# A change to a kernel

A Trainium2 kernel in Tile for eight cores. Each change is traced through the code before it is run; then its result is given, and at the end why.

## The inputs

From the reference program:

~~~python
D_MODEL = 1024
BATCH = 1
SEQ = 512
DEPTH = 1
CTX_LEN = 256
GRID_W = 64
W_R = 1280
H_R = 5
BW = W_R // H_R
LRU_C = 8.0
CONV_R = 4
CONV_R_LEFT = 2
W_G = 1024
H_G = 8
GC = W_G // H_G
CHUNK = 128
D_FF = 2816
N_MOD = 6
EPS = 1e-6
OFF_RX = 0
OFF_RG = OFF_RX + W_R
OFF_U = OFF_RG + W_R
OFF_V = OFF_U + W_G
OFF_GR = OFF_V + W_G
OFF_GG = OFF_GR + D_MODEL
N_IN = OFF_GG + D_MODEL
kernel_name = "hybrid_rglru_gmlp_convffn_diffusion_block"
_first_inputs = setup_float32
_narrow_inputs = setup_float32
~~~

The reference program's inputs, by name, type and shape, before any split over the cores:

~~~text
x: bfloat16 [1, 512, 1024]
c: bfloat16 [1, 1024]
ctx: bfloat16 [1, 256, 1024]
c_ctx: bfloat16 [1024]
w_mod: bfloat16 [1, 1024, 6144]
b_mod: bfloat16 [1, 6144]
g_norm1: bfloat16 [1, 1024]
w_in: bfloat16 [1, 1024, 6656]
conv_w: bfloat16 [1, 4, 1280]
conv_b: bfloat16 [1, 1280]
lru_lam: bfloat16 [1, 2, 1280]
lru_wa: bfloat16 [1, 2, 5, 256, 256]
lru_ba: bfloat16 [1, 2, 1280]
lru_wx: bfloat16 [1, 2, 5, 256, 256]
lru_bx: bfloat16 [1, 2, 1280]
g_v: bfloat16 [1, 1024]
w_s: bfloat16 [1, 8, 128, 128]
b_s: bfloat16 [1, 128, 8]
w_pr: bfloat16 [1, 1280, 1024]
w_pg: bfloat16 [1, 1024, 1024]
w_out: bfloat16 [1, 1024, 1024]
g_norm2: bfloat16 [1, 1024]
w_up: bfloat16 [1, 1024, 5632]
ffn_conv_w: bfloat16 [1, 3, 3, 2816]
ffn_conv_b: bfloat16 [1, 2816]
w_down: bfloat16 [1, 2816, 1024]
g_final: bfloat16 [1024]
~~~

## The kernel

This version passes the check below. Lines that stand in the diff are not repeated here, as marked.

~~~python
from concourse import mybir
import concourse.bass as bass
from concourse.masks import make_identity
BF = mybir.dt.bfloat16
F32 = mybir.dt.float32
AF = mybir.ActivationFunctionType
OP = mybir.AluOpType
ET = mybir.EngineType
GROUP = [list(range(8))]
HEAD_SRC = [0, 2, 4, 5, 7]
EPS = 1e-6
NLE = "natural_log_exp_and_others"
UORD = (0, 2, 1, 3)
def input_shard_spec():
    return {}
def kernel(tc, ins, outs):
    nc = tc.nc
    out = outs[0]
    V, S, G, T, SY = nc.vector, nc.scalar, nc.gpsimd, nc.tensor, nc.sync
    def send(dst, src, name, **kw):
        with tc.collective(replica_groups=GROUP, shared_outs=[dst], sems=1) as cc:
            (recv,) = cc.sems
            n = cc.remote_dma_broadcast_einops(dst, src, remote_sem=recv, **kw)
            cc.wait_inc(recv, n, acquire=[dst])
    with (tc.sbuf_pool(name="sb", bufs=1) as sb, tc.psum_pool(name="ps", bufs=1) as ps,
          tc.manual_schedule(engines={ET.SP, ET.Activation, ET.PE, ET.DVE, ET.Pool})):
# ... lines 27 to 39 stand in the diff
        ident = t([128, 128], BF, "ident")
        r8 = lambda v: v.rearrange("(k p) -> k p", p=128)
        S.dma_start(out=crow[0:8, :], in_=r8(ins["c"][0]))
        S.dma_start(out=crow[8:16, :], in_=r8(ins["c_ctx"]))
        S.dma_start(out=rows[0:48, :], in_=r8(ins["b_mod"][0]))
        S.dma_start(out=rows[48:56, :], in_=r8(ins["g_norm1"][0]))
        S.preload_act_table_set(NLE)
        def index(eng):
            p = eng.snap(eng.partition_id(), min_val=0, max_val=7)
            h = nc.s_assert_within(eng.snap((p * 5) >> 3), 0, 4, skip_runtime_bounds_check_because="core index is below 8")
            return p, h
        pid, head = index(SY)
        make_identity(nc, ident[:])
        pidg, headg = index(G)
        lrow = t([11, 256], BF, "lrow")
        frow = t([10, 352], BF, "frow")
        bsrow = t([1, 128], BF, "bsrow")
        wsq = t([128, 128], BF, "wsq")
        hs_ = bass.ds(headg * 256, 256)
        G.dma_start(out=lrow[0:4, :], in_=ins["conv_w"][0][:, hs_])
        G.dma_start(out=lrow[4:5, :], in_=ins["conv_b"][0:1, hs_])
        G.dma_start(out=lrow[5:7, :], in_=ins["lru_lam"][0][:, hs_])
        G.dma_start(out=lrow[7:9, :], in_=ins["lru_ba"][0][:, hs_])
        G.dma_start(out=lrow[9:11, :], in_=ins["lru_bx"][0][:, hs_])
        wmA = t([128, 8, 256], BF, "wmA", "W4")
        wmB = t([128, 8, 512], BF, "wmB", "W8")
        xc = t([128, 6, 1024], BF, "xc", "X12")
        xo = t([64, 1024], BF, "xo")
        wr = t([128, 8, 1024], BF, "wr", "W16")
        wa = t([128, 2, 2, 256], BF, "wa")
        wx = t([128, 2, 2, 256], BF, "wx")
        wpr = t([128, 10, 1024], BF, "wpr", "W20")
        wpg = t([128, 8, 1024], BF, "wpg", "P16")
        wmod = ins["w_mod"][0].rearrange("(k p) n -> p k n", p=128)
        win = ins["w_in"][0].rearrange("(k p) n -> p k n", p=128)
        for k in range(0, 8, 4):
            SY.dma_start(out=wmA[:, k:k + 4, :], in_=wmod[:, k:k + 4, bass.ds(pid * 256, 256)])
        for i in range(4):
            SY.dma_start(out=xc[:, 2 + i, :], in_=ins["x"][0][i * 128:(i + 1) * 128, :])
        onesb = t([128, 128], BF, "onesb")
# ... lines 80 to 85 stand in the diff
        for i in range(2):
            V.memset(pxp[i][:], 0.0)
        def warm(n, mov):
            p = bank("warm")
            for j in range(n):
                T.matmul(p[:], onesb[:], mov, start=(j == 0), stop=(j == n - 1))
        pc = bankb("pc")
        T.transpose(pc[:, 0:16], crow[:], ident[0:16, 0:16])
        e1 = t([128, 16], F32, "e1")
        S.activation(e1[:], pc[:, 0:16], AF.Exp, scale=-1.0)
        V.tensor_scalar(e1[:], e1[:], 1.0, None, OP.add)
        V.reciprocal(e1[:], e1[:])
        sc = t([128, 2, 8], BF, "sc")
        V.tensor_tensor(sc[:].rearrange("p a b -> p (a b)"), pc[:, 0:16], e1[:], OP.mult)
        def modcol(dst, w, blk, ncol):
            for k in range(8):
                T.matmul(dst, w[:, k, blk * 128:(blk + 1) * 128], sc[:, 0:ncol, k], start=(k == 0), stop=(k == 7))
        pm = bank("pm")
        for m in range(2):
            modcol(pm[:, 2 * m:2 * m + 2], wmA, m, 2)
        mA = t([128, 4], F32, "mA")
        V.tensor_copy(mA[:], pm[:, 0:4])
        V.tensor_copy(wr[:, 0, 0:1], mA[:, 0:1])
        gA = t([128, 16, 2], F32, "gA")
        send(gA[:].rearrange("p (r j) c -> p r (j c)", j=2), mA[:], "gA", repeat="R p f -> S p R f")
        prow = bankb("prow")
        T.transpose(prow[:, 0:56], rows[:], ident[0:56, 0:56])
        for i in range(2):
            T.transpose(prow[:, 64 + 12 * i:75 + 12 * i], lrow[:, i * 128:(i + 1) * 128], ident[0:11, 0:11])
        cols = t([128, 73], F32, "cols")
        lcol = t([128, 2, 12], F32, "lcol")
        warm(8, pxp[0][:, 0:512])
        G.dma_start(out=rows2[0:8, :], in_=r8(ins["g_norm2"][0]))
        G.dma_start(out=rows2[8:16, :], in_=r8(ins["g_final"]))
        G.dma_start(out=rows2[16:17, :], in_=ins["g_v"][0:1, bass.ds(pidg * 128, 128)])
        G.dma_start(out=frow[0:9, :], in_=ins["ffn_conv_w"][0].rearrange("a b c -> (a b) c")[:, bass.ds(pidg * 352, 352)])
        G.dma_start(out=frow[9:10, :], in_=ins["ffn_conv_b"][0:1, bass.ds(pidg * 352, 352)])
        G.dma_start(out=wsq[:], in_=ins["w_s"][0][bass.ds(pidg, 1)].rearrange("o a b -> (o a) b"))
        G.dma_start(out=bsrow[:], in_=ins["b_s"][0][:, bass.ds(pidg, 1)].rearrange("a o -> o a"), allow_slow_non_contiguous=True)
        gpad = [t([128, 10, 66], BF, f"gpad{i}") for i in range(3)]
        for i in range(3):
            G.memset(gpad[i][:], 0.0)
        for k in range(0, 8, 4):
            SY.dma_start(out=wr[:, k:k + 4, 0:256], in_=win[:, k:k + 4, bass.ds(head * 256, 256)])
        for i in range(2):
            SY.dma_start(out=xc[:, i, :], in_=ins["ctx"][0][i * 128:(i + 1) * 128, :])
        for k in range(0, 8, 4):
            SY.dma_start(out=wr[:, k:k + 4, 512:640], in_=win[:, k:k + 4, bass.ds(pid * 128 + 3584, 128)])
        for d in range(2):
            SY.dma_start(out=wa[:, d], in_=ins["lru_wa"][0][d, bass.ds(head, 1)].rearrange("o (k p) j -> p (o k) j", p=128))
            SY.dma_start(out=wx[:, d], in_=ins["lru_wx"][0][d, bass.ds(head, 1)].rearrange("o (k p) j -> p (o k) j", p=128))
        for k in range(0, 8, 4):
            SY.dma_start(out=wr[:, k:k + 4, 640:768], in_=win[:, k:k + 4, bass.ds(pid * 128 + 2560, 128)])
        SY.dma_start(out=xo[:], in_=ins["x"][0][bass.ds(pid * 64, 64), :])
        for k in range(0, 8, 4):
            SY.dma_start(out=wr[:, k:k + 4, 768:1024], in_=win[:, k:k + 4, bass.ds(pid * 256 + 4608, 256)])
        for k in range(0, 8, 4):
            SY.dma_start(out=wr[:, k:k + 4, 256:512], in_=win[:, k:k + 4, bass.ds(head * 256 + 1280, 256)])
        for k in range(0, 8, 2):
            SY.dma_start(out=wmB[:, k:k + 2, :], in_=wmod[:, k:k + 2, bass.ds(pid * 512 + 2048, 512)])
        for k in range(8):
            SY.dma_start(out=wpg[:, k, :], in_=ins["w_pg"][0][k * 128:(k + 1) * 128, :])
        for k in range(10):
            SY.dma_start(out=wpr[:, k, :], in_=ins["w_pr"][0][k * 128:(k + 1) * 128, :])
        ss = t([128, 6], F32, "ss")
        rs1 = t([128, 6], F32, "rs1")
        xs = t([128, 6, 1024], BF, "xs", "X16")
        def square(i, eng):
            if eng is S:
                S.activation(xs[:, i, :], xc[:, i, :], AF.Square, accum_out=ss[:, i:i + 1])
            else:
                V.scalar_tensor_tensor(xs[:, i, :], xc[:, i, :], 1.0, xc[:, i, :], OP.mult, OP.mult, accum_out=ss[:, i:i + 1])
        def rstd(i):
            s = slice(i, i + 2)
            S.activation(rs1[:, s], ss[:, s], AF.Ln, scale=1.0 / 1024, bias=epst[:])
            S.activation(rs1[:, s], rs1[:, s], AF.Exp, scale=-0.5)
        def scale(i):
            V.tensor_scalar(xs[:, i, :], xc[:, i, :], rs1[:, i:i + 1], None, OP.mult)
        square(2, S)
        square(3, V)
        rstd(2)
        square(4, S)
        V.tensor_copy(cols[:, 0:56], prow[:, 0:56])
        V.tensor_copy(lcol[:, :, 0:11], prow[:, 64:88].rearrange("p (a b) -> p a b", a=2)[:, :, 0:11])
        square(5, V)
        scale(2)
        scale(3)
        rstd(4)
        cdiag = t([128, 8, 128], BF, "cdiag")
        for j in range(4):
            for i in range(2):
                G.tensor_scalar(cdiag[:, 2 * j + i, :], ident[:], lcol[:, i, j:j + 1], None, OP.mult)
# ... lines 178 to 184 stand in the diff
        s1 = t([128, 2, 8], F32, "s1")
        V.tensor_tensor(gA[:], gA[:], cols[:, 0:16].unsqueeze(2).to_broadcast([128, 16, 2]), OP.add)
        for c in range(2):
            V.scalar_tensor_tensor(s1[:, c, :], gA[:, 8:16, c], 1.0, cols[:, 48:56], OP.add, OP.mult)
        def evac_x(k):
            dst, src = hT[:, k, 256:768], phx[k // 2][:, k % 2, :]
            if (k // 2) % 2 == 0:
                S.activation(dst, src, AF.Identity, scale=s1[:, 0, k:k + 1], bias=gA[:, k, 0:1])
            else:
                V.tensor_scalar(dst, src, s1[:, 0, k:k + 1], gA[:, k, 0:1], OP.mult, OP.add)
        square(0, S)
        KO = (0, 2, 1, 3, 4, 6, 5, 7)
        for k in KO:
            evac_x(k)
        square(1, V)
        rstd(0)
        scale(0)
        scale(1)
        prx = [bank(f"prx{i}") for i in range(2)]
        for n, k in enumerate(KO):
            for i in range(2):
                T.matmul(prx[i][:], wr[:, k, i * 128:(i + 1) * 128], hT[:, k, 256:768], start=(n == 0), stop=(n == 7))
        phc = [ps.tile([128, 4, 256], BF, name=f"phc{j}", tag="big", bufs=2) for j in range(2)]
        for i in range(2):
            for k in range(8):
                T.transpose(phc[k // 4][:, k % 4, i * 128:(i + 1) * 128], xs[:, i, k * 128:(k + 1) * 128], ident[:])
        S.copy(pxp[0][:, 261:773], prx[0][:])
        V.tensor_copy(pxp[1][:, 261:773], prx[1][:])
        for k in (0, 4, 1, 5, 2, 6, 3, 7):
            dst, src = hT[:, k, 0:256], phc[k // 4][:, k % 4, :]
            if k < 4:
                S.activation(dst, src, AF.Identity, scale=s1[:, 1, k:k + 1], bias=gA[:, k, 1:2])
            else:
                V.tensor_scalar(dst, src, s1[:, 1, k:k + 1], gA[:, k, 1:2], OP.mult, OP.add)
        xr = [t([128, 1024], BF, f"xr{i}") for i in range(2)]
        pcx = []
        for i in range(2):
            p = bank(f"pcx{i}")
# ... lines 223 to 229 stand in the diff
        sp = t([128, 2, 2], F32, "sp")
        ab = t([128, 2, 2], F32, "ab")
        S.activation(ab[:], lcol[:, :, 5:7], AF.Abs)
        S.activation(ab[:], ab[:], AF.Exp, scale=-1.0)
        S.activation(ab[:], ab[:], AF.Ln, bias=1.0)
        V.tensor_scalar(sp[:], lcol[:, :, 5:7], -1.0, 0.0, OP.mult, OP.max)
        V.tensor_tensor(sp[:], sp[:], ab[:], OP.add)
        V.tensor_scalar(sp[:], sp[:], -4.0, None, OP.mult)
        hb = t([128, 2, 4], F32, "hb")
# ... lines 239 to 298 stand in the diff
                pp[nm] = p = big("pg" + nm)
                for (o, a, n) in (((512, 256, 512),) if d == 0 else ((0, 256, 512),)):
                    for k in range(2):
                        T.matmul(p[:, o:o + n], w[:, d, k, i * 128:(i + 1) * 128], xr[k][:, a:a + n], start=(k == 0), stop=(k == 1))
            for nm, w in (("r", wa), ("i", wx)):
                p = pp[nm]
                full = p[:, 256:1024] if d == 0 else p[:, 0:768]
                for (o, a, n) in (((256, 0, 256),) if d == 0 else ((512, 768, 256),)):
                    for k in range(2):
                        T.matmul(p[:, o:o + n], w[:, d, k, i * 128:(i + 1) * 128], xr[k][:, a:a + n], start=(k == 0), stop=(k == 1))
                if nm == "r":
                    S.activation(aall[:, u, :], full, AF.Tanh, scale=0.5, bias=hb[:, i, d:d + 1])
                else:
                    gi[u] = t([128, 768], BF, f"gi{u}")
# ... lines 313 to 398 stand in the diff
        wup = t([128, 8, 2, 352], BF, "wup", "X12")
        wu = ins["w_up"][0].rearrange("(k p) (g n) -> p k g n", p=128, g=2)
        for k in range(0, 8, 2):
            for g in range(2):
                SY.dma_start(out=wup[:, k:k + 2, g, :], in_=wu[:, k:k + 2, g, bass.ds(pid * 352, 352)])
        for k in range(8):
            SY.dma_start(out=wout[:, k, :], in_=ins["w_out"][0][k * 128:(k + 1) * 128, :])
        wd0 = t([128, 8, 1024], BF, "wd0", "W16")
        wd1 = t([128, 6, 1024], BF, "wd1", "W12")
        wd2 = t([128, 6, 1024], BF, "wd2", "A12")
        wd3 = t([128, 4, 1024], BF, "wd3", "W8")
        wdt = {}
        for r in range(8):
            wdt[0, r] = wd0[:, r, :]
            wdt[1, r] = wd1[:, r, :] if r < 6 else wd3[:, r - 6, :]
            wdt[2, r] = wd2[:, r, :] if r < 6 else wd3[:, r - 4, :]
        def loaddown(i):
            n = 128 if i < 2 else 96
            for r in range(8):
                SY.dma_start(out=wdt[i, r][0:n, :], in_=ins["w_down"][0][r * 352 + i * 128:r * 352 + i * 128 + n, :])
        def hold(i, src):
# ... lines 420 to 447 stand in the diff
                bb = 4 * h + b
                for k in range(8):
                    T.matmul(po[:, b * 64:(b + 1) * 64], wout[:, k, bb * 128:(bb + 1) * 128], mm[:, k, :], start=(k == 0), stop=(k == 7))
            for b in range(4):
                bb = 4 * h + b
                V.scalar_tensor_tensor(x1[:, bb, :], po[:, b * 64:(b + 1) * 64], m2h[:, bb:bb + 1], x1[:, bb, :], OP.mult, OP.add)
            S.activation(sq[:, 4 * h:4 * h + 4, :], x1[:, 4 * h:4 * h + 4, :], AF.Square)
        for k in range(8):
            T.matmul(pss[:, 0:64], onesb[:], sq[:, k, :], start=(k == 0), stop=(k == 7))
        r2 = t([128, 64], F32, "r2")
        S.activation(r2[:], pss[:, 0:64], AF.Ln, scale=1.0 / 1024, bias=epst[:])
        S.activation(r2[:], r2[:], AF.Exp, scale=-0.5)
        h2o = t([128, 8, 64], BF, "h2o")
        h2 = [t([128, 8, 4, 64], BF, f"h2{h}", "W20" if h == 0 else "h2b") for h in range(2)]
        for h in range(2):
            hh = slice(4 * h, 4 * h + 4)
            V.tensor_tensor(mg[:, hh, :], x1[:, hh, :], r2[:].unsqueeze(1).to_broadcast([128, 4, 64]), OP.mult)
            for k in range(4 * h, 4 * h + 4):
                if k % 4 >= 2:
                    S.activation(h2o[:, k, :], mg[:, k, :], AF.Identity, scale=s2[:, k:k + 1], bias=gB[:, 8 + k:9 + k])
                else:
                    V.tensor_scalar(h2o[:, k, :], mg[:, k, :], s2[:, k:k + 1], gB[:, 8 + k:9 + k], OP.mult, OP.add)
        S.preload_act_table(AF.Gelu_apprx_tanh)
        with tc.collective(replica_groups=GROUP, shared_outs=[h2[0][:], h2[1][:]], sems=2) as cc:
            ns = []
            for h in range(2):
                ns.append(cc.remote_dma_broadcast_einops(h2[h][:].rearrange("p r k f -> p r (k f)"), h2o[:, 4 * h:4 * h + 4, :].rearrange("p k f -> p (k f)"),
                                                         remote_sem=cc.sems[h], repeat="R p f -> S p R f"))
            for h in range(2):
                cc.wait_inc(cc.sems[h], ns[h], acquire=[h2[h][:]])
        warm(10, h2o[:].rearrange("p a b -> p (a b)"))
        hold(1, h2[1][0:96, 0, 0, 0:1])
        hold(2, h2[1][0:96, 0, 0, 0:1])
        loaddown(1)
        loaddown(2)
        N3 = (128, 128, 96)
        pfg = [bank(f"pfg{i}") for i in range(3)]
        def upmm(p, g, i, ks):
# ... lines 486 to 525 stand in the diff
        for i in range(3):
            n = N3[i]
            for b in range(8):
                for r in range(8):
                    T.matmul(z[:, b * 64:(b + 1) * 64], wdt[i, r][0:n, b * 128:(b + 1) * 128], rC[i][0:n, r, :],
                             start=(i == 0 and b == 0 and r == 0), stop=(i == 2 and b == 7 and r == 7))
        x2 = t([128, 512], BF, "x2")
        sq2 = t([128, 512], BF, "sq3", "sq")
        pt = big("pt")
        for k in range(8):
            c = slice(k * 64, k * 64 + 64)
# ... lines 537 to 543 stand in the diff
            T.matmul(pt[0:64, k * 128:(k + 1) * 128], x2[:, k * 64:(k + 1) * 64], gfd[:, k, :], start=True, stop=True)
        r3 = t([64, 1], F32, "r3")
        S.activation(r3[:], ps3[0:64, 0:1], AF.Ln, scale=1.0 / 1024, bias=epst[0:64, :])
        S.activation(r3[:], r3[:], AF.Exp, scale=-0.5)
        yo = t([64, 1024], BF, "yo", "yl")
        ya = t([64, 2, 8, 512], BF, "ya", "P16")
        ov = out[0].rearrange("(r t) (h d) -> t h r d", t=64, h=2)
        S.activation(yo[:, 0:512], pt[0:64, 0:512], AF.Identity, scale=r3[:])
        V.tensor_scalar(yo[:, 512:1024], pt[0:64, 512:1024], r3[:], None, OP.mult)
        for h in range(2):
            send(ya[:, h], yo[:, h * 512:(h + 1) * 512], "ya", repeat="R p f -> S p R f")
            for r in range(0, 8, 4):
                SY.dma_start(out=ov[:, h, r:r + 4, :], in_=ya[:, h, r:r + 4, :])
~~~

## The check

Each version is built for the chip and then run in the instruction-level simulator with its race detector on. The run must end, and the outputs must be finite and agree with the reference within bounds. A version can fail by a data race, a semaphore race, a deadlock, NaN or inf, wrong values, a read of memory that it has not written, or a refusal by the build. The simulator fills memory that was never written with NaN and refuses most reads of bytes that still belong to an earlier tile. Tile gives a tile its slot at its first write; tiles of one tag take their slots in the order in which the code first writes them, while other ready work may be reordered; a deadlock over slots is found when the kernel is built.

## Change 1, to the kernel above

~~~diff
--- before.py
+++ after.py
@@ -27,13 +27,13 @@
         def t(shape, dt, name, tag=None):
             return sb.tile(shape, dt, name=name, tag=tag or name)
         def bank(name):
-            return ps.tile([128, 512], F32, name=name, tag="one", bufs=4)
+            return ps.tile([128, 512], F32, name=name, tag="one", bufs=3)
         def bankb(name):
-            return ps.tile([128, 1024], BF, name=name, tag="one", bufs=4)
+            return ps.tile([128, 1024], BF, name=name, tag="aux", bufs=1)
+        def aux(name):
+            return ps.tile([128, 512], F32, name=name, tag="aux", bufs=1)
         def big(name):
             return ps.tile([128, 1024], F32, name=name, tag="big", bufs=2)
-        def bigb(name):
-            return ps.tile([128, 2048], BF, name=name, tag="big", bufs=2)
         crow = t([16, 128], BF, "crow")
         rows = t([56, 128], BF, "rows")
         rows2 = t([17, 128], BF, "rows2")
@@ -80,6 +80,8 @@
         V.memset(onesb[:], 1.0)
         epst = t([128, 1], F32, "epst")
         V.memset(epst[:], EPS)
+        eps4 = t([128, 1], F32, "eps4")
+        V.memset(eps4[:], 4 * EPS)
         qt = t([128, 1], F32, "qt")
         V.memset(qt[:], 0.25)
         pxp = [t([128, 776], BF, f"pxp{i}") for i in range(2)]
@@ -178,7 +180,7 @@
         scale(4)
         scale(5)
         hT = t([128, 8, 768], BF, "hT", "W12")
-        phx = [ps.tile([128, 2, 512], BF, name=f"phx{j}", tag="big" if j % 2 else "one", bufs=2 if j % 2 else 4) for j in range(4)]
+        phx = [ps.tile([128, 2, 512], BF, name=f"phx{j}", tag="big" if j % 2 else "one", bufs=2 if j % 2 else 3) for j in range(4)]
         for i in range(4):
             for k in range(8):
                 T.transpose(phx[k // 2][:, k % 2, i * 128:(i + 1) * 128], xs[:, 2 + i, k * 128:(k + 1) * 128], ident[:])
@@ -223,7 +225,7 @@
             for j in range(4):
                 T.matmul(p[:], cdiag[:, 2 * j + i, :], pxp[i][:, 259 + j:771 + j], start=(j == 0), stop=(j == 3))
             pcx.append(p)
-        prc = [bank(f"prc{i}") for i in range(2)]
+        prc = [big(f"prc{i}") for i in range(2)]
         for i in range(2):
             for k in range(8):
                 T.matmul(prc[i][:, 0:256], wr[:, k, i * 128:(i + 1) * 128], hT[:, k, 0:256], start=(k == 0), stop=(k == 7))
@@ -239,60 +241,51 @@
         V.tensor_scalar(hb[:], lcol[:, :, 7:11], 0.5, None, OP.mult)
         S.activation(xr[0][:, 256:768], pcx[0][:], AF.Identity, bias=lcol[:, 0, 4:5])
         V.tensor_scalar(xr[1][:, 256:768], pcx[1][:], lcol[:, 1, 4:5], None, OP.add)
+        S.preload_act_table_set("exp_and_others")
         pv = bank("pv")
-        for n in range(4):
+        def vmm(n):
             for k in range(8):
                 T.matmul(pv[:, n * 128:(n + 1) * 128], hT[:, k, 256 + n * 128:384 + n * 128], wr[:, k, 512:640], start=(k == 0), stop=(k == 7))
-        S.preload_act_table(AF.Gelu_apprx_tanh)
+        vmm(0)
+        vmm(1)
         S.copy(pxp[0][:, 2:258], prc[0][:, 0:256])
         V.tensor_copy(pxp[1][:, 2:258], prc[1][:, 0:256])
-        pcc = [bank(f"pcc{i}") for i in range(2)]
-        pf = bankb("pf")
-        for i in range(3):
-            n = 128 if i < 2 else 96
-            T.transpose(pf[0:n, i * 10:i * 10 + 10], frow[:, i * 128:i * 128 + n], ident[0:10, 0:10])
-        T.transpose(pf[:, 128:256], wsq[:], ident[:])
-        T.transpose(pf[:, 256:273], rows2[:], ident[0:17, 0:17])
-        for k in range(8):
-            T.transpose(pf[:, 512 + k * 64:576 + k * 64], xo[:, k * 128:(k + 1) * 128], ident[0:64, 0:64])
+        pcc = [big(f"pcc{i}") for i in range(2)]
         for i in range(2):
             for j in range(4):
                 T.matmul(pcc[i][:, 0:256], cdiag[:, 2 * j + i, :], pxp[i][:, j:j + 256], start=(j == 0), stop=(j == 3))
+        vmm(2)
+        vmm(3)
+        for i in range(2):
+            V.tensor_scalar(xr[i][:, 0:256], pcc[i][:, 0:256], lcol[:, i, 4:5], None, OP.add)
+        for i in range(2):
+            V.tensor_copy(xr[i][:, 768:1024], xr[i][:, 0:256])
+        vq = t([128, 512], F32, "vq", "yl")
+        vt = t([128, 512], F32, "vt", "rgel")
         vg = t([128, 4, 128], BF, "vg")
-        S.activation(vg[:].rearrange("p a b -> p (a b)"), pv[:], AF.Gelu_apprx_tanh)
-        S.preload_act_table_set("exp_and_others")
-        for i in range(2):
-            V.tensor_scalar(xr[i][:, 0:256], pcc[i][:, 0:256], lcol[:, i, 4:5], None, OP.add)
-        for i in range(2):
-            V.tensor_copy(xr[i][:, 768:1024], xr[i][:, 0:256])
-        vsq = t([128, 4, 128], BF, "vsq", "sq")
-        V.tensor_tensor(vsq[:], vg[:], vg[:], OP.mult)
+        vgf = vg[:].rearrange("p a b -> p (a b)")
+        def vgelu():
+            S.activation(vq[:], pv[:], AF.Square, scale=0.044715 ** 0.5)
+            V.scalar_tensor_tensor(vt[:], vq[:], 1.0, pv[:], OP.add, OP.mult)
+            S.activation(vt[:], vt[:], AF.Tanh, scale=0.7978845608028654)
+            V.scalar_tensor_tensor(vgf, vt[:], 1.0, pv[:], OP.add, OP.mult)
+            vsq = t([128, 4, 128], BF, "vsq", "sq")
+            V.tensor_tensor(vsq[:], vg[:], vg[:], OP.mult)
+            V.tensor_reduce(vss[:], vsq[:], mybir.AxisListType.X, OP.add)
+            send(vssg[:], vss[:], "vss", repeat="R p f -> S p R f")
         vss = t([128, 4], F32, "vss")
-        V.tensor_reduce(vss[:], vsq[:], mybir.AxisListType.X, OP.add)
         vssg = t([128, 8, 4], F32, "vssg")
-        send(vssg[:], vss[:], "vss", repeat="R p f -> S p R f")
         aall = t([128, 4, 768], F32, "aall", "A12")
         gi, a2 = {}, {}
         a2all = t([128, 4, 768], F32, "a2all", "X16")
         fcol = t([128, 3, 10], F32, "fcol")
-        fdiag = t([128, 27, 128], BF, "fdiag")
+        fdiag = t([128, 9, 128], BF, "fdiag")
         gfd = t([128, 8, 128], BF, "gfd")
-        for i in range(3):
-            n = 128 if i < 2 else 96
-            V.tensor_copy(fcol[0:n, i, :], pf[0:n, i * 10:i * 10 + 10])
-        V.tensor_copy(cols[:, 56:73], pf[:, 256:273])
-        wsT = t([128, 128], BF, "wsT")
-        V.tensor_copy(wsT[:], pf[:, 128:256])
-        x1 = t([128, 8, 64], F32, "x1")
-        V.tensor_copy(x1[:].rearrange("p a b -> p (a b)"), pf[:, 512:1024])
-        for i in range(2):
-            n = 128 if i < 2 else 96
-            for j in range(9):
-                G.tensor_scalar(fdiag[0:n, i * 9 + j, 0:n], ident[0:n, 0:n], fcol[0:n, i, j:j + 1], None, OP.mult)
         def xmm(p, o):
             for k in range(8):
                 T.matmul(p, wr[:, k, o:o + 128], hT[:, k, 256:768], start=(k == 0), stop=(k == 7))
-        for n_, u in enumerate(UORD):
+        mt = {}
+        def gates(u, between=None):
             d, i = u // 2, u % 2
             pp = {}
             for nm, w in (("r", wa), ("i", wx)):
@@ -313,86 +306,112 @@
                     S.activation(gi[u][:], full, AF.Tanh, scale=0.5, bias=hb[:, i, 2 + d:3 + d])
                     x0 = 0 if d == 0 else 256
                     V.scalar_tensor_tensor(gi[u][:], gi[u][:], 1.0, xr[i][:, x0:x0 + 768], OP.add, OP.mult)
+            if between:
+                between()
             S.activation(aall[:, u, :], aall[:, u, :], AF.Exp, scale=sp[:, i, d:d + 1], bias=sp[:, i, d:d + 1])
             a2[u] = a2all[:, u, :]
             V.tensor_tensor(a2[u], aall[:, u, :], aall[:, u, :], OP.mult)
-            if n_ == 1:
-                pu = bank("pu")
-                xmm(pu[:], 640)
-        S.preload_act_table(AF.Sqrt)
-        pbs = bank("pbs")
-        T.matmul(pbs[:, 0:128], onesb[0:1, :], bsrow[:], start=True, stop=True)
-        bsb = t([128, 128], BF, "bsb")
-        V.tensor_copy(bsb[:], pbs[:, 0:128])
-        pm2 = bank("pm2")
-        for m in range(4):
-            modcol(pm2[:, m:m + 1], wmB, m, 1)
-        mB = t([128, 4], F32, "mB")
-        V.tensor_copy(mB[:], pm2[:, 0:4])
-        gB = t([128, 32], F32, "gB")
-        send(gB[:].rearrange("p (r j) -> p r j", j=4), mB[:], "gB", repeat="R p f -> S p R f")
-        pgt = [bank(f"pgate{j}") for j in range(2)]
-        for j in range(2):
-            xmm(pgt[j][:], 768 + 128 * j)
-        prg = [big(f"prg{i}") for i in range(2)]
-        for i in range(2):
-            xmm(prg[i][:, 0:512], 256 + 128 * i)
-        vr = t([128, 4], F32, "vr")
-        V.tensor_reduce(vr[:], vssg[:].rearrange("p r f -> p f r"), mybir.AxisListType.X, OP.add)
-        mt, hs = {}, {}
-        for n, u in enumerate(UORD):
-            mt[u] = t([128, 768], BF, f"m{u}", f"m{n}")
+        def root(u):
+            mt[u] = t([128, 768], BF, f"m{u}", f"m{UORD.index(u)}")
             S.activation(mt[u][:], a2[u], AF.Sqrt, scale=-0.25, bias=qt[:])
-            if n == 0:
-                S.activation(vr[:], vr[:], AF.Sqrt, scale=1.0 / 1024, bias=epst[:])
-        S.preload_act_table(AF.Gelu_apprx_tanh)
-        sA = t([128, 8, 3, 64], BF, "sA")
-        sB = t([128, 8, 2, 64], BF, "sB")
-        ug = t([128, 512], BF, "ug")
-        yg = t([128, 4, 128], BF, "yg")
-        S.activation(ug[:], pu[:], AF.Gelu_apprx_tanh)
-        for j in range(2):
-            S.activation(sA[:, :, j, :], pgt[j][:].rearrange("p (s f) -> p s f", s=8), AF.Tanh, scale=0.5)
-        rgel = t([128, 2, 512], BF, "rgel")
-        for i in range(2):
-            S.activation(rgel[:, i, :], prg[i][:, 0:512], AF.Gelu_apprx_tanh)
-        S.preload_act_table_set(NLE)
-        yl = t([128, 2, 512], BF, "yl")
-        s2 = t([128, 8], F32, "s2")
-        m2h = t([128, 8], F32, "m2h")
-        for n_, u in enumerate(UORD):
+        def scan(u):
             V.tensor_tensor(gi[u][:], gi[u][:], mt[u][:], OP.mult)
             hs[u] = t([128, 768], BF, f"hs{u}")
             if u < 2:
                 V.tensor_tensor_scan(hs[u][:], aall[:, u, :], gi[u][:], 0.0, OP.mult, OP.add)
             else:
                 V.tensor_tensor_scan(hs[u][:, ::-1], aall[:, u, ::-1], gi[u][:, ::-1], 0.0, OP.mult, OP.add)
-            if n_ == 0:
-                V.reciprocal(vr[:], vr[:])
-                for n in range(4):
-                    G.tensor_scalar(vg[:, n, :], vg[:, n, :], vr[:, n:n + 1], None, OP.mult)
-                psx = bank("psx")
-                for n in range(4):
-                    T.matmul(psx[:, n * 128:(n + 1) * 128], vg[:, n, :], wsT[:], start=True, stop=True)
-                S.activation(yg[:].rearrange("p a b -> p (a b)"), psx[:], AF.Identity, scale=cols[:, 72:73])
-            elif n_ == 2:
-                V.tensor_tensor(yg[:], yg[:], bsb[:].unsqueeze(1).to_broadcast([128, 4, 128]), OP.add)
-                V.tensor_tensor(sA[:, :, 2, :], yg[:].rearrange("p a (s f) -> p (a s) f", f=64), ug[:].rearrange("p (s f) -> p s f", s=8), OP.mult)
-                V.tensor_tensor(gB[:], gB[:], cols[:, 16:48], OP.add)
-                V.scalar_tensor_tensor(s2[:], gB[:, 16:24], 1.0, cols[:, 56:64], OP.add, OP.mult)
-                V.tensor_scalar(m2h[:], gB[:, 0:8], 0.5, None, OP.mult)
-                rA = t([128, 8, 3, 64], BF, "rA", "W4")
-                send(rA[:], sA[:], "rA", rearrange="R p S a f -> S p R a f")
-            else:
-                i = n_ // 2
-                E = G if i == 0 else V
-                E.tensor_tensor(yl[:, i, :], hs[i][:, 256:768], hs[2 + i][:, 0:512], OP.add)
-                E.tensor_tensor(sB[:, :, i, :], yl[:, i, :].rearrange("p (s f) -> p s f", s=8), rgel[:, i, :].rearrange("p (s f) -> p s f", s=8), OP.mult)
+        def y_r(i, E):
+            E.tensor_tensor(yl[:, i, :], hs[i][:, 256:768], hs[2 + i][:, 0:512], OP.add)
+            E.tensor_tensor(sB[:, :, i, :], yl[:, i, :].rearrange("p (s f) -> p s f", s=8), rgel[:, i, :].rearrange("p (s f) -> p s f", s=8), OP.mult)
+        hs = {}
+        sA = t([128, 8, 3, 64], BF, "sA")
+        sB = t([128, 8, 2, 64], BF, "sB")
+        ug = t([128, 512], BF, "ug")
+        yg = t([128, 4, 128], BF, "yg")
+        s2 = t([128, 8], F32, "s2")
+        m2h = t([128, 8], F32, "m2h")
+        vr = t([128, 4], F32, "vr")
+        gates(0, vgelu)
+        gates(2)
+        pu = bank("pu")
+        xmm(pu[:], 640)
+        pf = bankb("pf")
+        for i in range(3):
+            n = 128 if i < 2 else 96
+            T.transpose(pf[0:n, i * 10:i * 10 + 10], frow[:, i * 128:i * 128 + n], ident[0:10, 0:10])
+        T.transpose(pf[:, 128:256], wsq[:], ident[:])
+        T.transpose(pf[:, 256:273], rows2[:], ident[0:17, 0:17])
+        for k in range(8):
+            T.transpose(pf[:, 512 + k * 64:576 + k * 64], xo[:, k * 128:(k + 1) * 128], ident[0:64, 0:64])
+        for i in range(3):
+            n = 128 if i < 2 else 96
+            V.tensor_copy(fcol[0:n, i, :], pf[0:n, i * 10:i * 10 + 10])
+        V.tensor_copy(cols[:, 56:73], pf[:, 256:273])
+        wsT = t([128, 128], BF, "wsT")
+        V.tensor_copy(wsT[:], pf[:, 128:256])
+        x1 = t([128, 8, 64], F32, "x1")
+        V.tensor_copy(x1[:].rearrange("p a b -> p (a b)"), pf[:, 512:1024])
+        S.preload_act_table(AF.Sqrt)
+        root(0)
+        root(2)
+        V.tensor_reduce(vr[:], vssg[:].rearrange("p r f -> p f r"), mybir.AxisListType.X, OP.add)
+        S.activation(vr[:], vr[:], AF.Sqrt, scale=1.0 / 1024, bias=eps4[:])
+        S.preload_act_table_set("exp_and_others")
+        V.reciprocal(vr[:], vr[:])
+        for n in range(4):
+            G.tensor_scalar(vg[:, n, :], vg[:, n, :], vr[:, n:n + 1], None, OP.mult)
+        scan(0)
+        pm2 = aux("pm2")
+        for m in range(4):
+            modcol(pm2[:, m:m + 1], wmB, m, 1)
+        T.matmul(pm2[:, 128:256], onesb[0:1, :], bsrow[:], start=True, stop=True)
+        mB = t([128, 4], F32, "mB")
+        V.tensor_copy(mB[:], pm2[:, 0:4])
+        bsb = t([128, 128], BF, "bsb")
+        V.tensor_copy(bsb[:], pm2[:, 128:256])
+        gB = t([128, 32], F32, "gB")
+        send(gB[:].rearrange("p (r j) -> p r j", j=4), mB[:], "gB", repeat="R p f -> S p R f")
+        pgt = [bank(f"pgate{j}") for j in range(2)]
+        xmm(pgt[0][:], 768)
+        gates(1)
+        scan(2)
+        gates(3)
+        xmm(pgt[1][:], 896)
+        psx = aux("psx")
+        for n in range(4):
+            T.matmul(psx[:, n * 128:(n + 1) * 128], vg[:, n, :], wsT[:], start=True, stop=True)
+        prg = [big(f"prg{i}") for i in range(2)]
+        for i in range(2):
+            xmm(prg[i][:, 0:512], 256 + 128 * i)
+        S.preload_act_table(AF.Sqrt)
+        root(1)
+        root(3)
+        S.preload_act_table(AF.Gelu_apprx_tanh)
+        rgel = t([128, 2, 512], BF, "rgel2", "rgel")
+        yl = t([128, 2, 512], BF, "yl2", "yl")
+        S.activation(ug[:], pu[:], AF.Gelu_apprx_tanh)
+        S.activation(yg[:].rearrange("p a b -> p (a b)"), psx[:], AF.Identity, scale=cols[:, 72:73])
+        for i in range(2):
+            S.activation(rgel[:, i, :], prg[i][:, 0:512], AF.Gelu_apprx_tanh)
+        for j in range(2):
+            S.activation(sA[:, :, j, :], pgt[j][:].rearrange("p (s f) -> p s f", s=8), AF.Tanh, scale=0.5)
+        S.preload_act_table_set(NLE)
+        scan(1)
+        y_r(0, G)
+        scan(3)
+        y_r(1, V)
         rB = t([128, 8, 2, 64], BF, "rB", "xr0")
         send(rB[:], sB[:], "rB", rearrange="R p S a f -> S p R a f")
-        n = 96
+        V.tensor_tensor(yg[:], yg[:], bsb[:].unsqueeze(1).to_broadcast([128, 4, 128]), OP.add)
+        V.tensor_tensor(sA[:, :, 2, :], yg[:].rearrange("p a (s f) -> p (a s) f", f=64), ug[:].rearrange("p (s f) -> p s f", s=8), OP.mult)
+        rA = t([128, 8, 3, 64], BF, "rA", "W4")
+        send(rA[:], sA[:], "rA", rearrange="R p S a f -> S p R a f")
+        V.tensor_tensor(gB[:], gB[:], cols[:, 16:48], OP.add)
+        V.scalar_tensor_tensor(s2[:], gB[:, 16:24], 1.0, cols[:, 56:64], OP.add, OP.mult)
+        V.tensor_scalar(m2h[:], gB[:, 0:8], 0.5, None, OP.mult)
         for j in range(9):
-            G.tensor_scalar(fdiag[0:n, 18 + j, 0:n], ident[0:n, 0:n], fcol[0:n, 2, j:j + 1], None, OP.mult)
+            G.tensor_scalar(fdiag[:, j, :], ident[:], fcol[:, 0, j:j + 1], None, OP.mult)
         for j in range(8):
             G.tensor_scalar(gfd[:, j, :], ident[:], cols[:, 64 + j:65 + j], None, OP.mult)
         wout = t([128, 8, 1024], BF, "wout", "X16")
@@ -420,28 +439,28 @@
             for r in range(8):
                 V.tensor_copy(wdt[i, r][0:96, 0:1], src)
         b3 = lambda p: p[:].rearrange("p (a b) -> p a b", a=8)
-        ppg = bank("ppg")
-        for b in range(8):
-            for r in range(8):
-                T.matmul(ppg[:, b * 64:(b + 1) * 64], wpg[:, r, b * 128:(b + 1) * 128], rA[:, r, 2, :], start=(r == 0), stop=(r == 7))
         mg = t([128, 8, 64], F32, "mg")
         g4 = lambda a: a.rearrange("p (r j) f -> p r j f", j=2)
-        V.scalar_tensor_tensor(g4(mg[:]), rA[:, 4:8, 0:2, :], 1.0, g4(b3(ppg)), OP.add, OP.mult)
         mr = t([128, 8, 64], F32, "mr", "cdiag")
         mm = t([128, 8, 64], BF, "mm")
+        ppr = bank("ppr")
+        for b in range(8):
+            for k in range(10):
+                T.matmul(ppr[:, b * 64:(b + 1) * 64], wpr[:, k, b * 128:(b + 1) * 128], rB[:, HEAD_SRC[k // 2], k % 2, :], start=(k == 0), stop=(k == 9))
+        V.scalar_tensor_tensor(g4(mr[:]), rA[:, 0:4, 0:2, :], 1.0, g4(b3(ppr)), OP.add, OP.mult)
         for h in range(2):
-            ppr = bank("ppr")
+            ppg = bank("ppg")
             for b in range(4):
                 bb = 4 * h + b
-                for k in range(10):
-                    T.matmul(ppr[:, b * 64:(b + 1) * 64], wpr[:, k, bb * 128:(bb + 1) * 128], rB[:, HEAD_SRC[k // 2], k % 2, :], start=(k == 0), stop=(k == 9))
+                for r in range(8):
+                    T.matmul(ppg[:, b * 64:(b + 1) * 64], wpg[:, r, bb * 128:(bb + 1) * 128], rA[:, r, 2, :], start=(r == 0), stop=(r == 7))
             hh = slice(4 * h, 4 * h + 4)
-            V.scalar_tensor_tensor(g4(mr[:, hh, :]), rA[:, 2 * h:2 * h + 2, 0:2, :], 1.0, ppr[:, 0:256].rearrange("p (r j f) -> p r j f", r=2, j=2), OP.add, OP.mult)
+            V.scalar_tensor_tensor(g4(mg[:, hh, :]), rA[:, 4 + 2 * h:6 + 2 * h, 0:2, :], 1.0, ppg[:, 0:256].rearrange("p (r j f) -> p r j f", r=2, j=2), OP.add, OP.mult)
             V.tensor_tensor(mm[:, hh, :], mg[:, hh, :], mr[:, hh, :], OP.add)
         hold(0, rB[0:96, 0, 0, 0:1])
         loaddown(0)
         sq = t([128, 8, 64], BF, "sq2", "sq")
-        pss = bank("pss")
+        pss = aux("pss")
         for h in range(2):
             po = big("po")
             for b in range(4):
@@ -486,40 +505,54 @@
             n = N3[i]
             for k in ks:
                 T.matmul(p[0:n, :], wup[:, k, g, i * 128:i * 128 + n], h2[k // 4][:, :, k % 4, :], start=(k == 0), stop=(k == 7))
-        for i in range(3):
+        for i in (1, 2, 0):
             upmm(pfg[i], 0, i, range(4))
-        for i in range(3):
+        for i in (1, 2, 0):
             upmm(pfg[i], 0, i, range(4, 8))
             n = N3[i]
-            V.tensor_copy(gpad[i][0:n, 1:9, 1:65], pfg[i][0:n, :].rearrange("p (a b) -> p a b", a=8))
+            S.copy(gpad[i][0:n, 1:9, 1:65], pfg[i][0:n, :].rearrange("p (a b) -> p a b", a=8))
         rC = [t([128, 8, 64], BF, f"rC{i}") for i in range(3)]
         z = None
-        def conv(i):
+        def gel(i, src):
+            n = N3[i]
+            gl = t([128, 512], BF, f"gl{i}", f"m{i}")
+            S.activation(gl[0:n, :], src, AF.Gelu_apprx_tanh, bias=fcol[0:n, i, 9:10])
+            return gl
+        def convpe(i):
             n = N3[i]
             p = big("pfc")
             for j in range(9):
                 a, b = j // 3, j % 3
-                T.matmul(p[0:n, 0:512], fdiag[0:n, i * 9 + j, 0:n], gpad[i][0:n, a:a + 8, b:b + 64], start=(j == 0), stop=(j == 8))
-            gl = t([128, 512], BF, f"gl{i}", f"m{i}")
-            S.activation(gl[0:n, :], p[0:n, 0:512], AF.Gelu_apprx_tanh, bias=fcol[0:n, i, 9:10])
-            return gl
+                T.matmul(p[0:n, 0:512], fdiag[0:n, j, 0:n], gpad[i][0:n, a:a + 8, b:b + 64], start=(j == 0), stop=(j == 8))
+            return gel(i, p[0:n, 0:512])
+        def convdve(i):
+            n = N3[i]
+            acc = t([128, 8, 64], F32, f"acc{i}", f"gi{i}")
+            for j in range(9):
+                a, b = j // 3, j % 3
+                src = gpad[i][0:n, a:a + 8, b:b + 64]
+                if j == 0:
+                    V.tensor_scalar(acc[0:n], src, fcol[0:n, i, j:j + 1], None, OP.mult)
+                else:
+                    V.scalar_tensor_tensor(acc[0:n], src, fcol[0:n, i, j:j + 1], acc[0:n], OP.mult, OP.add)
+            return gel(i, acc[0:n].rearrange("p a b -> p (a b)"))
         def up(i):
-            p = bank("pfu")
-            upmm(p, 1, i, range(8))
-            return p
+            p = big("pfu")
+            upmm(p[:, 0:512], 1, i, range(8))
+            return p[:, 0:512]
         def combine(i, gl, pu_):
             n = N3[i]
             a = t([128, 8, 64], BF, f"act{i}")
             V.tensor_tensor(a[0:n].rearrange("p s f -> p (s f)"), pu_[0:n, :], gl[0:n, :], OP.mult)
             send(rC[i][0:n], a[0:n], f"rC{i}", rearrange="R p S f -> S p R f")
-        g0 = conv(0)
+        g0 = convpe(0)
+        g1 = convdve(1)
         u0 = up(0)
         combine(0, g0, u0)
-        g1 = conv(1)
         u1 = up(1)
         combine(1, g1, u1)
+        g2 = convdve(2)
         u2 = up(2)
-        g2 = conv(2)
         combine(2, g2, u2)
         S.preload_act_table_set(NLE)
         z = bank("z")
@@ -537,7 +570,7 @@
             V.scalar_tensor_tensor(x2[:, c], z[:, c], gB[:, 24 + k:25 + k], x1[:, k, :], OP.mult, OP.add)
             if k % 4 == 3:
                 S.activation(sq2[:, (k - 3) * 64:(k + 1) * 64], x2[:, (k - 3) * 64:(k + 1) * 64], AF.Square)
-        ps3 = bank("ps3")
+        ps3 = aux("ps3")
         for k in range(8):
             T.matmul(ps3[0:64, 0:1], sq2[:, k * 64:(k + 1) * 64], onesb[:, 0:1], start=(k == 0), stop=(k == 7))
         for k in range(8):
~~~

### Trace

1. Hunks in order.
 - Helpers: tag "one" goes 4→3 slots; `bankb` moves to new tag "aux" (1 slot); `aux()` is new; `bigb` is dropped.
 - `eps4` [128,1] is added.
 - `phx`: the "one" count becomes 3.
 - `prc` and `pcc` move to "big".
 - `pv` is filled in two halves; a hand-built gelu uses `vq` (tag yl) and `vt` (tag rgel); `fdiag` shrinks 27→9.
 - The gate loop becomes `gates/root/scan/y_r`, called in a new order; `pf`, `pm2` and `psx` sit in "aux"; `rB` is sent before `rA`.
 - `ppr` is taken whole and `ppg` in halves; `pss` goes to "aux".
 - The FFN conv is split: PE for 0, VectorE into `acc{i}` (tag gi{i}) for 1 and 2; `pfu` goes to "big"; `gpad` is evacuated by S; `ps3` goes to "aux".

2. PSUM size. "one" 3×2 KiB, "aux" 1×2 KiB and "big" 2×4 KiB make 3+1+4 = 8 banks. The Trainium skill's PSUM page gives 8 banks of 2 KiB per partition, so it fits exactly. No printed line still calls `bigb`.

3. Does "one" with three slots deadlock? First writes: pm s0, warm s1, phx0 s2, phx2 s0 (after the `mA` copy), prx0 s1 (warm has no reader), prx1 s2 (after `evac_x` 0 and 1), pcx0 s0 (evac of k=4,5), pcx1 s1 (after `S.copy(pxp[0]...prx[0])`), pv s2 (after the prx1 copy). In the middle: pu s0 after `xr[0]` takes pcx0, pgate0 s1 after `xr[1]` takes pcx1, pgate1 s2 after the `vgf` write inside `gates(0, vgelu)`. Late: ppr s0 after the `ug` gelu, ppg s1 and s2 after the two `sA` tanh, warm s0 after `mr`, pfg1 s1, pfg2 s2, pfg0 s0, z s1 after the `S.copy` of pfg1. The order (1,2,0) sets the order of the first writes, and each freeing reader stands earlier in the code.

4. "big": phx1, phx3, phc0, phc1, prc0, prc1, pcc0, pcc1, then r/i pairs for u=0,2,1,3, prg0, prg1, po, po, pfc, pfu0, pfu1, pfu2, pt. pcc0 needs prc0 drained by `S.copy(pxp[0][:, 2:258]...)`, printed before it. Pair u=0 needs the two `xr[i][:, 0:256]` adds, also before. pfu1 takes pfc's slot after `gel(0)`; pfu2 takes pfu0's after `combine(0...)`; pt takes pfu1's after `combine(1...)`. No cycle.

5. "aux", one slot: pc, prow, pf, pm2, psx, pss, ps3. prow waits for the `sc` product. pf waits for the `cols`/`lcol` copies. pm2 waits for the four kinds of copy out of pf, which VectorE meets before `V.tensor_reduce(vr...)`. psx waits for `mB` and `bsb`; pss for the `yg` Identity; ps3 for the `r2` Ln. Each reader precedes the next writer.

6. Do the engine queues close a loop around the vr exchange? S: gates(0), vgelu, gates(2), roots 0 and 2, vr Sqrt, then gates(1). V: pf copies, reduce of `vssg`, reciprocal, scan(0), `mB`. T: gates(2), pu, pf, pm2, pgate0, gates(1). G: the `vg` scaling after the reciprocal. The `vss` send was issued in gates(0) on every core before any of these waits, so the remote data depends on nothing later. For its slot, T's pm2 needs only the pf copies, which V reaches before its vr wait.

7. pm2 holds four columns and the bias broadcast at 128:256. Could V's `mB` copy of 0:4 collide with T's matmul into 128:256? All T writes are traced first, and Tile serializes two engines on one bank within a tensor. For the flags, each modcol group is complete before the next `start=True`; clearing bits leaves data, as the skill's PSUM page says. `pv` in S Square and V is ordered through `vq`, and `pcc` between the halves of `vmm` uses other banks.

8. Gelu values. Square with scale √0.044715 gives 0.044715x²; `vt` = (1+that)·x; tanh at 0.79788; `vg` = (1+tanh)·x = 2·gelu. Then `vss` is 4 times the old sum, and sqrt(4·mean + 4·EPS) with `eps4` is twice the old root, so vg/vr is unchanged. Each `V.scalar_tensor_tensor` in `vgelu` has one PSUM tensor input (pv) and one from SBUF. `vss` and `vssg` are bound before `vgelu` is called.

9. Table sets. Tanh and Exp fall in exp_and_others; Square is budgeted as a cheap 1-ULP function, and such functions appear in every set by the skill's ScalarE page, though that page does not list Square there by name. Sqrt is preloaded at both root pairs and the second exp set before gates(1). The `sA` Tanh stays under the gelu set as before.

10. Reused SBUF tags. vq is 512×4 = 2048 B, yl2 2×512×2 = 2048, yo 2048; vt and rgel2 are equal too. vq and vt have their last readers in vgelu, long before yl2 and rgel2 are written. acc1 and acc2 (2048 B) enlarge gi1 and gi2 from 1536: +1024 B, against −18·256 = −4608 for fdiag. The last readers of gi1 and gi2 are the scans. mt tags stay m0..m3 through `UORD.index`, and gl{i} follows in m0..m2.

11. Moved reads. scan(0) needs gi0, mt0 and aall[0], made by gates(0) and root(0). y_r(0) reads hs0 and hs2, both scanned; y_r(1) comes after scan(3). `fcol[:,0]` is fully written (n=128), so fdiag for block 0 is complete; blocks 1 and 2 use `fcol[0:n]` only, so rows 96:128 of block 2 remain untouched.

12. rB reuses xr0, whose readers end with gates(3); rA reuses wmA, last read by `pm`. `send` names both in shared_outs, and the tile dependencies cover the local release; the printed lines do not show the ready signal itself. The rB-before-rA order is the same on all cores, and T consumes rB first in ppr.

13. Merge slices. `mr` whole: rA[:,0:4,0:2] is [128,4,2,64] against ppr 512 columns. `mg` half h: rA[:,4+2h:6+2h] against ppg 0:256, mapped to blocks 4h..4h+3. The matmul loops use bb = 4h+b with columns b·64. Each block is covered once.

14. convdve: j=0 writes acc[0:n] from gpad windows, j=1..8 accumulate in place element by element in F32, with all operands at partition 0. gpad interiors come from `S.copy` and the borders from the G memset. Shapes [n,8,64] agree. z keeps its single start at i=0, b=0, r=0, and ps3 now lies outside its bank.

15. Weighing: no fault was followed through to a failure. The riskiest new access is the single "aux" slot, closed by the copies of `pf` standing before the vr wait; the smaller doubts are Square under the exp set and the unseen ready signals for the reordered sends. The forecast is a pass.

Verdict before the run: it passes the check (chance of passing: 82 in 100).

### Result

The version passed the check.

## Why change 1 passed

A near version deadlocked:

~~~text
concourse.bass_interp.DeadlockException: Deadlock detected!
Tile pgr_492 (needed by I-493, InstMatmult from kernel.py::295) is waiting for a slot of tag 'big' of pool 'ps' (bufs=2); all of that tag's slots are held by pcc0_445, pcc1_446.
If the tiles on a line above must be live at the same time, raise bufs= for their tag or give some of them another tag.
Core 0, ins I-494, InstMatmult from kernel.py::295 deadlocked waiting for instruction I-493, InstMatmult from kernel.py::295 to start in instruction I-494
Core 0, ins I-496, InstMatmult from kernel.py::295 deadlocked waiting for instruction I-493, InstMatmult from kernel.py::295 to start in instruction I-496
[cut]
~~~

From that version to this one:

~~~diff
--- before.py
+++ after.py
@@ -345,7 +345,4 @@
         for k in range(8):
             T.transpose(pf[:, 512 + k * 64:576 + k * 64], xo[:, k * 128:(k + 1) * 128], ident[0:64, 0:64])
-        for i in range(2):
-            for j in range(4):
-                T.matmul(pcc[i][:, 0:256], cdiag[:, 2 * j + i, :], pxp[i][:, j:j + 256], start=(j == 0), stop=(j == 3))
         for i in range(3):
             n = 128 if i < 2 else 96
~~~

The change moves `pcc` from tag "one" to `big`, which keeps `bufs=2`, so `pcc0` and `pcc1` fill both slots. The first gate tile, `pp[nm] = p = big("pg" + nm)` in `gates(0, vgelu)`, can start only when one of them has had all of its accesses; its partner `pp["i"]` needs the other slot. In the passing code the `pcc` matmuls stand between `vmm(1)` and `vmm(2)`, and the last readers, `V.tensor_scalar(xr[i][:, 0:256], pcc[i][:, 0:256], ...)`, follow before any gate. Nothing later touches `pcc`.

The near version kept that loop and repeated it after the `xo` transposes into `pf`, behind `gates(0, vgelu)` and `gates(2)`. A tile's release depends on all of its accessors, so `pcc0` and `pcc1` stayed held until those later matmuls. TensorE, in the code's order here, had `pgr_492` in front of them. The message names this: `I-493` needs `pgr_492`, tag 'big' has `bufs=2`, and the slots are held by `pcc0_445` and `pcc1_446`. The next matmuls wait for `I-493`. That the repeated loop is the accessor holding them is read from the one differing hunk; the uncut lines do not print it.

The rule (code, message, and Tile's release on all accessors) is that a slot's last access must precede the tile waiting for it. The passing run is a simulator result; no chip run is shown.

The trace in hindsight. The forecast was right. Step 4 decided it: it lists `pcc0`, `pcc1` and then the gate pairs on "big", and notes that the two `xr[i][:, 0:256]` adds stand before the first pair. Step 15 ranked the "aux" slot as the riskiest access, while the near run broke on "big"; the pass shows neither blocked. Step 9 rested on an inference that `Square` sits in the exp set, and step 12 left the unseen ready signals of the `rB` and `rA` sends open. The simulator pass met no failure at either; it does not settle the activation table on a chip.

To carry over. When tiles move to a PSUM tag with few slots, list every write and read of each tile and confirm that the last one stands, in engine order, before the first write of the tile that reuses its slot. A leftover copy of a moved matmul block counts as such an access.
